# A change to a kernel

A Trainium2 kernel in raw Bass. Each change is traced through the code before it is run; then its result is given, and at the end why.

## The inputs

From the reference program:

~~~python
D_MODEL = 1024
BATCH = 1
SEQ = 256
DEPTH = 2
DEC_BATCH = 8
DEC_SEQ = 4
PAST_LEN = 1024
PAGE_SIZE = 128
HEAD_DIM = 64
MIX_W = D_MODEL
CONV_CH = MIX_W // 4
CONV_WIDTH = 31
ATTN_GROUPS = ((128, 1), (512, 4), (2048, 16))
HEADS_PER_GROUP = (MIX_W - CONV_CH) // 2 // HEAD_DIM // len(ATTN_GROUPS)
ATTN_HEADS = HEADS_PER_GROUP * len(ATTN_GROUPS)
ATTN_W = ATTN_HEADS * HEAD_DIM
ATTN_SCALE = HEAD_DIM ** -0.5
RWKV_HEADS = (MIX_W - CONV_CH - ATTN_W) // HEAD_DIM
RWKV_W = RWKV_HEADS * HEAD_DIM
LORA_DECAY = 64
LORA_AAA = 64
LORA_GATE = 128
LNX_EPS = 64e-5
ROPE_THETA = 10000.0
MEM_TOKENS = 256
XATTN_HEADS = 4
XATTN_HEAD_DIM = D_MODEL // XATTN_HEADS
D_FF = 2816
NORM_EPS = 1e-6
A_COLS = 2 * CONV_CH
B_COLS = 3 * ATTN_W
C_COLS = 3 * RWKV_W + LORA_DECAY + LORA_AAA + LORA_GATE
IN_COLS = A_COLS + B_COLS + C_COLS
F32 = jnp.float32
kernel_name = 'hymba_conv_dilated_rwkv7_macaron_step'
~~~

The reference program's inputs, by name, type and shape:

~~~text
x_prompt: float32 [1, 256, 1024]
x_sample: float32 [8, 4, 1024]
cache_conv: float32 [2, 8, 30, 256]
cache_win1_k: float32 [2, 8, 128, 2, 64]
cache_win1_v: float32 [2, 8, 128, 2, 64]
cache_win2_k: float32 [2, 8, 512, 2, 64]
cache_win2_v: float32 [2, 8, 512, 2, 64]
cache_win3_k: float32 [2, 8, 1024, 2, 64]
cache_win3_v: float32 [2, 8, 1024, 2, 64]
state_shift: float32 [2, 8, 1408]
state_wkv: float32 [2, 8, 6, 64, 64]
cache_mem_k: float32 [2, 8, 256, 4, 256]
cache_mem_v: float32 [2, 8, 256, 4, 256]
mem_prompt: float32 [1, 256, 1024]
ffn1_norm: float32 [2, 1024]
ffn1_w_gate: float32 [2, 1024, 2816]
ffn1_w_up: float32 [2, 1024, 2816]
ffn1_w_down: float32 [2, 2816, 1024]
mix_norm: float32 [2, 1024]
w_in: float32 [2, 1024, 3072]
w_out: float32 [2, 1024, 1024]
conv_w: float32 [2, 31, 256]
conv_b: float32 [2, 256]
conv_ln_g: float32 [2, 256]
conv_ln_b: float32 [2, 256]
rwkv_shift_mix: float32 [2, 1408]
rwkv_w0: float32 [2, 384]
rwkv_w_up: float32 [2, 64, 384]
rwkv_a0: float32 [2, 384]
rwkv_a_up: float32 [2, 64, 384]
rwkv_g_up: float32 [2, 128, 384]
rwkv_k_k: float32 [2, 384]
rwkv_k_a: float32 [2, 384]
rwkv_r_k: float32 [2, 6, 64]
rwkv_lnx_g: float32 [2, 384]
rwkv_lnx_b: float32 [2, 384]
xattn_norm: float32 [2, 1024]
mem_norm: float32 [2, 1024]
xattn_w_q: float32 [2, 1024, 1024]
xattn_w_kv: float32 [2, 1024, 2048]
xattn_w_o: float32 [2, 1024, 1024]
ffn2_norm: float32 [2, 1024]
ffn2_w_gate: float32 [2, 1024, 2816]
ffn2_w_up: float32 [2, 1024, 2816]
ffn2_w_down: float32 [2, 2816, 1024]
final_norm: float32 [1024]
~~~

## The kernel

This version passes the check below. Parts that the changes do not touch are left out, as marked.

~~~python
from contextlib import ExitStack
import numpy as np
import concourse.bass as bass
from concourse import mybir
F32 = mybir.dt.float32
F32R = mybir.dt.float32r
ALU = mybir.AluOpType
ACT = mybir.ActivationFunctionType
AX_X = mybir.AxisListType.X
P = 128
DEPTH, D_MODEL, D_FF = 2, 1024, 2816
TP, DEC_BATCH, DEC_SEQ = 256, 8, 4
TS = DEC_BATCH * DEC_SEQ
T = TP + TS
PAST_LEN = 1024
MEM = 256
KT = D_MODEL // P
FT = D_FF // P
HD = 64
TAPS = 31
HIST = TAPS - 1
GROUPS = ((128, 1), (512, 4), (2048, 16))
G = len(GROUPS)
CACHED = tuple(min(w, PAST_LEN) for w, _ in GROUPS)
ATTN_SCALE, X_SCALE = HD ** -0.5, 256 ** -0.5
NORM_EPS, CONV_EPS, LNX_EPS = 1e-6, 1e-5, 64e-5
HALF_DECAY = 0.5 * float(np.exp(-0.5))
NEG = -1e30
J = 3
LEVELS = (2, 4, 8, 16, 32, 64)
K_BANKS = (1, 2, 3, 6, 0, 7)
V_BANKS = (6, 7, 6, 7, 0, 1, 2, 3)
IN_CUT = (18, 20)
# ... lines 34 to 39 stand in the diff
K_EARLY = 4
PRESUM = {"mix": 4, "xattn": KT - 1, "ffn2": KT - 1}
STAGES = (("ffn1", 33), ("in", 12), ("wink", 4), ("winv", 4), ("out", 4), ("q", 4), ("kv", 8),
          ("memk", 8), ("memv", 8), ("o", 4), ("ffn2", 33))
UNIT = SLAB // 2
# ... lines 45 to 50 stand in the diff
for _i in range(MEMK_EARLY):
    ORDER.remove(("memk", _i))
    ORDER.insert(ORDER.index(("kv", _i + K_EARLY // 2)) + 1, ("memk", _i))
SLAB_AT = {key: n for n, key in enumerate(ORDER)}
NSLAB = len(ORDER)
UNITS, NUNIT, UNIT_OF_SLAB = {}, 0, {}
for _n, (_name, _i) in enumerate(ORDER):
    if _name not in CACHES:
        UNITS.setdefault(_name, NUNIT)
        UNIT_OF_SLAB[_n] = NUNIT
        NUNIT += 2
def kv_unit(i):
    return UNIT_OF_SLAB[SLAB_AT["kv", i // 2]] + i % 2
SLAB_OF_UNIT = {u + half: (n, half) for n, u in UNIT_OF_SLAB.items() for half in range(2)}
RUN_ENDS = (UNITS["out"], UNITS["o"], NUNIT)
ROUNDS = NSLAB // NSLOT
REST = NSLAB - ROUNDS * NSLOT
ARENA = 23910
NSTORE = 9
PAR, NPAR = {}, 0
for _name, _n in (("ffn1", 8), ("mix", 8), ("xattn", 8), ("mem", 8), ("ffn2", 8), ("final", 8), ("conv_w", 2 * TAPS),
                  ("conv_b", 2), ("conv_g", 2), ("conv_beta", 2), ("shift", NC_TILES), ("w0", J), ("a0", J),
                  ("k_k", J), ("k_a", J), ("r_k", J), ("lnx_g", J), ("lnx_b", J), ("state_shift", NC_TILES * 8),
                  ("lora", 2 * J * P)):
    PAR[_name] = NPAR
    NPAR += _n
CON, NCON = {}, 0
for _name, _n in (("ident", P), ("ones", P), ("heads", P), ("turn", P), ("cos", T), ("sin", T), ("mask", 2 * G * TP),
                  ("mask_s", G * (P + TS)), ("level1", 2 * P), ("levels", len(LEVELS) * P), ("strict", P), ("upper", P),
                  ("s_masks", 6 * TS), ("s_batch", DEC_BATCH), ("scan", J * T)):
    CON[_name] = NCON
    NCON += _n
def constants():
    c = np.zeros((P, NCON), np.float32)
    def put(name, a, rows=P):
        a = np.asarray(a, np.float32).reshape(rows, -1)
        c[:rows, CON[name]:CON[name] + a.shape[1]] = a
    i = np.arange(P)
    put("ident", np.eye(P))
    put("ones", np.ones((P, P)))
    put("heads", i[:, None] // HD == i[None] // HD)
# ... lines 92 to 97 left out
    pos = np.concatenate([np.arange(TP), np.tile(PAST_LEN + np.arange(DEC_SEQ), DEC_BATCH)]).astype(np.float32)
# ... lines 99 to 108 left out
    ms = np.full((DEC_BATCH, 2, DEC_SEQ, G, P + TS), NEG)
    key = np.arange(P)
    for b in range(DEC_BATCH):
        for t in range(DEC_SEQ):
# ... lines 113 to 115 left out
            ms[b, :, t, 0, P + DEC_SEQ * b:P + DEC_SEQ * b + t + 1] = 0
            ms[b, :, t, 1:, P + DEC_SEQ * b + t] = 0
# ... lines 118 to 125 left out
    same = (t // DEC_SEQ == s // DEC_SEQ)
    small = [level(1), level(2), level(1).T, same & (t < s), same & (t <= s), same & (t <= s)]
    put("s_masks", np.concatenate([m[:TS, :TS] for m in small], 1), rows=TS)
    put("s_batch", i[:TS, None] // DEC_SEQ == np.arange(DEC_BATCH)[None], rows=TS)
    keep = np.ones((P, J, T))
    keep[:, :, 0:TP:P] = 0
    keep[:, :, TP::DEC_SEQ] = 0
# ... lines 133 to 150 left out
    def value(self, l, name):
        return l * self.total + (self.total + (self.known.get(name, 1) if self.known else 1))
# ... lines 153 to 156 left out
def program(nc, x_in, mem_in, stream, small, consts, conv_hist, wkv_in, copies, outs, known=None):
    (y_out, conv_out, kv_out, shift_out, wkv_p_out, wkv_s_out, memk_out, memv_out) = outs
    known = known or {}
    with ExitStack() as ctx:
# ... lines 161 to 164 left out
        bank = [ctx.enter_context(nc.psum_tensor(f"bank{i}", [P, 512], F32)) for i in range(8)]
# ... lines 166 to 181 left out
        arena = sb("arena", [P, ARENA])
# ... lines 183 to 221 left out
        qz_own = qz.rearrange("p k (b c) -> p k b c", b=DEC_BATCH)[:, :, :, 0:DEC_SEQ]
        xstat = take(4, 9)
        pz = qx.rearrange("p k t -> p (k t)")[:, 0:2 * DEC_BATCH * 132].rearrange("p (k c) -> p k c", k=2)
        pz_own = pz.rearrange("p k (b c) -> p k b c", b=DEC_BATCH)[:, :, :, 0:P] \
            .rearrange("p k b (h c) -> p k h b c", h=4)[:, :, :, :, 0:DEC_SEQ]
        top[0] = 0
        xs = take(NC_TILES, T)
        qkv = take(3 * G, T)
        up = take(2, HIST + TP)
        us = take(2, DEC_BATCH * (HIST + DEC_SEQ))
# ... lines 232 to 238 left out
        shift_o = take(NC_TILES, 1 + DEC_BATCH)
        base2 = top[0]
        f = take(NC_TILES, 1 + TP + DEC_BATCH * (1 + DEC_SEQ))
        wid = 1 + TP + DEC_BATCH * (1 + DEC_SEQ)
        ld, cl, w_c, w_p, w_i = (take(J, T) for _ in range(5))
# ... lines 244 to 278 left out
        us4 = us.rearrange("p a (b t) -> p a b t", b=DEC_BATCH)
        f_p = f[:, :, 0:1 + TP]
        f_s = f[:, :, 1 + TP:].rearrange("p c (b t) -> p c b t", b=DEC_BATCH)
        def bt(ap):
            return ap.rearrange("p (b t) -> p b t", t=DEC_SEQ)
        tensor_done, vector_done, scalar_done = sem("tensor_done"), sem("vector_done"), sem("scalar_done")
# ... lines 285 to 292 left out
        stored = sem("stored")
        copied = sem("copied")
        TL, VL, SL, PL = (Line(s, known.get(n)) for s, n in ((tensor_done, "t"), (vector_done, "v"), (scalar_done, "s"),
                                                             (pool_done, "p")))
# ... lines 297 to 321 left out
        def _(pool):
# ... lines 323 to 328 left out
            pool.wait_ge(con_landed, 32)
            for l in range(DEPTH):
                n_stores[0] = 0
                PL.begin_layer()
                def presum(tag):
                    for k in range(1, PRESUM[tag]):
                        pool.wait_ge(scalar_done, SL.value(l, (tag, "sq", k)))
                        if k > 1:
                            pool.wait_ge(pool_done, PL.value(l, (tag, "added", k - 1)))
                        PL.done(nc.gpsimd.tensor_tensor(sq[:, 0, :], sq[:, 0, :], sq[:, k, :], ALU.add), (tag, "added", k))
                presum("mix")
                pool.wait_ge(vector_done, VL.value(l, ("ffn1", "x", 1)))
                pool.wait_ge(tensor_done, TL.value(l, ("ffn1", "down", 1)))
                pool.dma_start(us4[:, :, :, 0:HIST], conv_hist[l]).then_inc(layer_landed, 16)
                pool.wait_ge(vector_done, VL.value(l, ("glu", 1)))
                par = par_all[:, l, :]
                def products(tap):
                    for ch in range(2):
                        w = par[:, PAR["conv_w"] + ch * TAPS + tap:PAR["conv_w"] + ch * TAPS + tap + 1]
                        bias = par[:, PAR["conv_b"] + ch:PAR["conv_b"] + ch + 1]
                        out = prod[:, tap % 2, ch, :] if tap else ycv[:, ch, :]
                        for o, i in ((out[:, 0:TP], up[:, ch, tap:tap + TP]), (bt(out[:, TP:T]), us4[:, ch, :, tap:tap + DEC_SEQ])):
                            if tap:
                                p_ = nc.gpsimd.tensor_scalar(o, i, w, None, ALU.mult)
                            else:
                                p_ = nc.gpsimd.tensor_scalar(o, i, w, bias, ALU.mult, ALU.add)
                            PL.done(p_)
                    PL.done(p_, ("products", tap))
                products(0)
                products(1)
                for tap in range(1, TAPS):
                    if tap + 1 < TAPS:
                        if tap > 1:
                            pool.wait_ge(pool_done, PL.value(l, ("summed", tap - 1)))
                        products(tap + 1)
                    pool.wait_ge(pool_done, PL.value(l, ("products", tap)))
                    if tap > 1:
                        pool.wait_ge(pool_done, PL.value(l, ("summed", tap - 1)))
                    PL.done(nc.gpsimd.tensor_tensor(ycv, ycv, prod[:, tap % 2], ALU.add), ("summed", tap))
                store(conv_out[l, :, :, 0:HIST], up[:, :, TP:TP + HIST], "conv_p")
                store(conv_out[l, :, :, HIST:].rearrange("p a (b t) -> p a b t", b=DEC_BATCH)[:, 0],
                      us4[:, 0, :, DEC_SEQ:], "conv_s0")
                store(conv_out[l, :, :, HIST:].rearrange("p a (b t) -> p a b t", b=DEC_BATCH)[:, 1],
                      us4[:, 1, :, DEC_SEQ:], "conv_s1")
                store(shift_out[l], shift_o, "shift")
                pool.wait_ge(vector_done, VL.value(l, "roped"))
                pool.wait_ge(scalar_done, SL.value(l, ("in", IN_TILES - 1)))
                store(kv_out[l], qkv[:, G:3 * G, :], "kv")
                pool.wait_ge(vector_done, VL.value(l, ("state", 1)))
                store(wkv_p_out[l], st, "wkv_p")
                pool.wait_ge(vector_done, VL.value(l, "wkv_s"))
                store(wkv_s_out[l], wkv_s, "wkv_s")
                pool.wait_ge(vector_done, VL.value(l, "rwkv_out"))
                pool.dma_start(memx, mem_in).then_inc(mem_landed, 16)
                presum("xattn")
                pool.wait_ge(scalar_done, SL.value(l, ("kx", KT - 1)))
                store(memk_out[l], kx, "memk")
                pool.wait_ge(scalar_done, SL.value(l, ("vx", 7)))
                store(memv_out[l], vx, "memv")
                presum("ffn2")
            assert n_stores[0] == NSTORE
            pool.wait_ge(vector_done, VL.value(DEPTH - 1, ("final", "h", KT - 1)))
            pool.dma_start(y_out, h[:]).then_inc(stored, 16)
            pool.wait_ge(stored, 16 * (NSTORE * DEPTH + 1))
        def landed(l, n):
            s = n % NSLOT
            per = ROUNDS + (s < REST)
            return slab_landed[s], l * (16 * per) + 16 * (n // NSLOT + 1)
        def raw_unit(u):
            n, half = SLAB_OF_UNIT[u]
            return slots[:, n % NSLOT, half * UNIT:(half + 1) * UNIT]
        def next_unit(u):
            return u + NW if all(not u < end <= u + NW for end in RUN_ENDS) else None
        def unit_head(u):
            return u // 2
        def sample_out(a):
            return a[:, :, TP:T].rearrange("p (h a) c -> p a h c", a=2)
        def head_columns():
            return bank[4][:, 0:2 * P].rearrange("p (a h c) -> p a h c", a=2, h=4)
        def reached(l, line, name):
            return line.sem, line.value(l, name)
        def store_value(l, name):
            return l * (16 * NSTORE) + 16 * store_known.get(name, 1)
        @block.tensor
        def _(pe):
            pe.sem_inc(tensor_done, TL.total)
            pe.wait_ge(start_landed, 32)
            mm = nc.tensor.matmul
            for l in range(DEPTH):
# ... lines 418 to 426 left out
                def split(u, k):
                    pe.wait_ge(vector_done, VL.value(l, ("lo", u)))
                    return tuple(w[:, u % NW, :].rearrange("p (k c) -> p k c", k=k) for w in (w_hi, w_lo))
# ... lines 430 to 442 left out
                def ffn(tag):
                    sum_squares(tag)
                    for t in range(FT):
                        gb, ub = (t % 2) * 2, (t % 2) * 2 + 1
                        claim(gb, (VL, (tag, "gated", t)))
                        claim(ub, (VL, (tag, "hid", t)))
                        for b, o in ((gb, 0), (ub, 1)):
                            u = UNITS[tag] + 2 * t + o
                            hi, lo_ = split(u, KT)
                            for k in range(KT):
                                if t == 0 and o == 0:
                                    pe.wait_ge(vector_done, VL.value(l, (tag, "h_lo", k)))
                                i = mm3(bank[b][:, 0:T], (hi[:, k, :], lo_[:, k, :]), (h_hi[:, k, :], h_lo[:, k, :]),
                                        k == 0, k == KT - 1)
                            TL.done(i, ("unit", u))
                            TL.done(i, (tag, "up" if o else "gate", t))
                    for q in range(2 * FT):
                        half, t = divmod(q, FT)
                        u = UNITS[tag] + 2 * FT + q // 2
                        if q % 2 == 0:
                            hi, lo_ = split(u, 2)
                        if half == 0:
                            pe.wait_ge(vector_done, VL.value(l, (tag, "hid_lo", t)))
                        for d in range(4):
                            b = 4 + d if half == 0 else d
                            if t == 0:
                                claim(b, (VL, (tag, "x", half)))
                            s_ = slice(d * P, (d + 1) * P)
                            i = mm3(bank[b][:, 0:T], (hi[:, q % 2, s_], lo_[:, q % 2, s_]), (hid_hi[:, t, :], hid_lo[:, t, :]),
                                    t == 0, t == FT - 1)
                        if q % 2 == 1:
                            TL.done(i, ("unit", u))
                        if t == FT - 1:
                            TL.done(i, (tag, "down", half))
                def columns(tag, first, tiles, src, src_name, banks, reader):
                    for t in tiles:
                        b = banks[t % len(banks)]
                        claim(b, reader(t))
                        hi, lo_ = split(first + t, KT)
                        for k in range(KT):
                            if t == 0:
                                pe.wait_ge(*reached(l, *src_name(k)))
                            i = mm3(bank[b][:, 0:src[0].shape[2]], (hi[:, k, :], lo_[:, k, :]), (src[0][:, k, :], src[1][:, k, :]),
                                    k == 0, k == KT - 1)
                        TL.done(i, ("unit", first + t))
                        TL.done(i, (tag, "cols", t))
# ... lines 489 to 495 stand in the diff
                def project(tiles):
                    columns("in", UNITS["in"], tiles, (h_hi, h_lo), lambda k: (VL, ("mix", "h_lo", k)), range(7), in_reader)
                project(range(IN_CUT[0]))
                lora = par_all[:, l, PAR["lora"]:PAR["lora"] + 2 * J * P]
                pe.wait_ge(scalar_done, SL.value(l, "lo_tanh"))
                pe.wait_ge(vector_done, VL.value(l, "lo_gate"))
                for kind, rows, off, src in ((0, slice(0, 64), 0, tmp[0:64, 0, :]), (1, slice(64, P), 0, xs[64:P, C_LO, :]),
                                             (2, slice(0, P), J * P, xs[:, C_G, :])):
                    for j in range(J):
                        b = (kind * J + j) % 7
                        claim(b, (SL, ("lora", kind, j)))
                        i = mm(bank[b][:, 0:T], lora[rows, off + j * P:off + (j + 1) * P], src, start=True, stop=True)
                        TL.done(i, ("lora", kind, j))
                project(range(IN_CUT[0], IN_CUT[1]))
                for j in range(J):
                    claim(j, (SL, ("kk_norm", j)))
                    pe.wait_ge(scalar_done, SL.value(l, "kk_sq"))
                    TL.done(mm(bank[j][:, 0:T], heads, tmp[:, j, :], start=True, stop=True), ("kk_ss", j))
                project(range(IN_CUT[1], IN_TILES))
                for j in range(J):
                    claim(3 + j, (SL, ("bonus", j)))
                    pe.wait_ge(vector_done, VL.value(l, ("rkr", J - 1)))
                    TL.done(mm(bank[3 + j][:, 0:T], heads, oT[:, j, :], start=True, stop=True), ("bonus", j))
                def vt(j, ct):
                    return xs[:, C_V + j, ct * P:(ct + 1) * P] if ct < 2 else xs[:, C_V + j, TP:T]
                def tile(a, j, ct):
                    return a[:, j, ct * P:(ct + 1) * P] if ct < 2 else a[:, j, TP:T]
                def hh_rows(a, hh):
                    return a[hh * HD:(hh + 1) * HD]
                pair_of = ((a_p, b_p), (b_p, a_p), (k_p, a_p), (b_p, r_p), (k_p, r_p))
                def pair(ct, kind, banks):
                    for hh in range(2):
                        claim(banks[hh], (VL, ("pair", ct, kind, hh)))
                        for j in range(J):
                            i = mm(bank[banks[hh]][:, j * P:(j + 1) * P], hh_rows(tile(pair_of[kind][0], j, ct), hh),
                                   hh_rows(tile(pair_of[kind][1], j, ct), hh), start=True, stop=True)
                        TL.done(i, ("pair", ct, kind, hh))
                def token_rows(ct, kind, b):
                    claim(b, (SL, ("tok", ct, kind)))
                    for j in range(J):
                        s_ = vt(j, ct) if kind == 2 else tile((b_p, k_p)[kind], j, ct)
# ... lines 537 to 619 left out
                for m in range(len(LEVELS)):
# ... lines 621 to 627 left out
                    elif m == 3:
# ... lines 629 to 664 left out
                for j in range(J):
                    for b_ in range(DEC_BATCH):
                        col = TP + b_ * DEC_SEQ
                        for hh in range(2):
                            i = mm(bank[5][hh * HD:(hh + 1) * HD, j * TS + b_ * DEC_SEQ:j * TS + (b_ + 1) * DEC_SEQ],
                                   hh_rows(wkv_s[:, j, b_], hh), hh_rows(a_p[:, j, col:col + DEC_SEQ], hh), start=True, stop=True)
# ... lines 671 to 709 left out
                for j in range(J):
# ... lines 711 to 716 left out
                    for b_ in range(DEC_BATCH):
                        col = TP + b_ * DEC_SEQ
                        for hh in range(2):
                            i = mm(bank[4][hh * HD:(hh + 1) * HD, j * TS + b_ * DEC_SEQ:j * TS + (b_ + 1) * DEC_SEQ],
                                   hh_rows(wkv_s[:, j, b_], hh), hh_rows(r_p[:, j, col:col + DEC_SEQ], hh), start=False,
# ... lines 722 to 733 left out
                def conv_sum(step):
# ... lines 735 to 739 left out
                    for ch in range(2):
                        i = mm(bank[7][:, 0:T], ones, (ycv if step == "mean" else yc2)[:, ch, :], start=ch == 0, stop=ch == 1)
# ... lines 742 to 792 left out
                def cache_scores(pair):
# ... lines 794 to 797 left out
                    for b_ in (2 * pair, 2 * pair + 1):
# ... lines 799 to 801 left out
                        for t in range(DEC_SEQ):
# ... lines 803 to 845 left out
                for b_ in range(DEC_BATCH):
# ... lines 847 to 851 left out
                    for t in range(DEC_SEQ):
# ... lines 853 to 860 left out
                for part in (0, 1):
                    for t in range(NW):
                        hi, lo_ = split(UNITS["out"] + t, KT)
# ... lines 864 to 871 left out
                        if part:
                            TL.done(i, ("unit", UNITS["out"] + t))
                            TL.done(i, ("out", "cols", t))
                columns("out", UNITS["out"], range(NW, KT), (h_hi, h_lo), lambda k: (VL, "attn_lo"), range(7),
# ... lines 876 to 883 left out
                columns("q", UNITS["q"], range(KT), (h_hi, h_lo), lambda k: (VL, ("xattn", "h_lo", k)), range(7), lambda t: (SL, ("qx", t)))
# ... lines 885 to 967 left out
                columns("o", UNITS["o"], range(KT), (ox_hi, ox_lo), lambda k: (VL, "oxs_lo"),
# ... lines 969 to 976 left out
        def _(act):
# ... lines 978 to 980 left out
            for l in range(DEPTH):
# ... lines 982 to 984 left out
                def split(u):
                    if u is None:
                        return
                    act.wait_ge(*landed(l, SLAB_OF_UNIT[u][0]))
                    if u >= NW:
                        act.wait_ge(tensor_done, TL.value(l, ("unit", u - NW)))
                    else:
                        held = max(v for v in range(NUNIT) if v % NW == u % NW)
                        act.wait_ge(tensor_done, TL.value_before(l, ("unit", held)))
                    copy(w_hi[:, u % NW, :], raw_unit(u), ("hi", u))
                def square(tag, src, n, k, out=sq):
                    SL.done(fn(out[:, k, 0:n], src[:, k, 0:n], ACT.Square), (tag, "sq", k))
                def root(tag, rs_, n):
                    SL.done(fn(warm, con[:, CON["ones"]:CON["ones"] + 1], ACT.Sqrt))
                    act.wait_ge(tensor_done, TL.value(l, (tag, "ss")))
                    SL.done(fn(rs_[:, 0:n], bank[7][:, 0:n], ACT.Sqrt, bias=NORM_EPS, scale=1.0 / D_MODEL), (tag, "rms"))
                def rms(tag, src, rs_, n, ready, between=lambda: None, hi=None, meanwhile=lambda k: None):
                    for k in range(KT):
                        if tag == "mix" and k < 4:
                            continue
                        ready(k)
                        square(tag, src, n, k)
                    between()
                    root(tag, rs_, n)
                    if hi is not None:
                        for k in range(KT):
                            meanwhile(k)
                            act.wait_ge(vector_done, VL.value(l, (tag, "h", k)))
                            copy(hi[:, k, 0:n], h[:, k, 0:n], (tag, "h_hi", k))
                def ffn(tag, ready, between=lambda: None):
                    first = UNITS[tag]
                    rms(tag, x, rs, T, ready, between, h_hi)
                    for t in range(FT):
                        act.wait_ge(tensor_done, TL.value(l, (tag, "gate", t)))
                        if t >= 2:
                            act.wait_ge(vector_done, VL.value(l, (tag, "gated", t - 2)))
                        SL.done(fn(th[:, t % 2, :], bank[(t % 2) * 2][:, 0:T], ACT.Tanh, scale=0.5), (tag, "tanh", t))
                        split(next_unit(first + 2 * t))
                        split(next_unit(first + 2 * t + 1))
                        act.wait_ge(vector_done, VL.value(l, (tag, "hid", t)))
                        copy(hid_hi[:, t, :], hid[:, t, :], (tag, "hid_hi", t))
                    for u in range(first + 2 * FT, first + 3 * FT):
                        split(next_unit(u))
                        if tag == "ffn1" and u == first + 2 * FT + FT // 2 + 3:
                            act.wait_ge(vector_done, VL.value(l, (tag, "x", 0)))
                            for k in range(4):
                                square("mix", x, T, k)
# ... lines 1032 to 1043 stand in the diff
                    elif t in (12, 14):
# ... lines 1045 to 1051 stand in the diff
                SL.done(fn(tmp[:, 1, :], xs[:, C_G, :], ACT.Tanh, scale=0.5), "g_tanh")
                SL.done(fn(tmp[0:64, 0, :], xs[0:64, C_LO, :], ACT.Tanh), "lo_tanh")
                for t in range(IN_CUT[0] - 2, IN_CUT[0]):
                    project(t)
                act.wait_ge(vector_done, VL.value(l, "halves"))
                for kind in range(3):
                    for j in range(J):
                        b = (kind * J + j) % 7
                        act.wait_ge(tensor_done, TL.value(l, ("lora", kind, j)))
                        if kind == 2:
                            copy(gz[:, j, :], bank[b][:, 0:T], ("lora", kind, j))
                        else:
                            SL.done(fn((ld, aa)[kind][:, j, :], bank[b][:, 0:T], ACT.Tanh, scale=0.5,
                                       bias=halves[:, kind * J + j:kind * J + j + 1]), ("lora", kind, j))
                act.wait_ge(vector_done, VL.value(l, "kk"))
                SL.done(fn(tmp, kk, ACT.Square), "kk_sq")
                for t in range(IN_CUT[0], IN_CUT[1]):
                    project(t)
                for j in range(J):
                    act.wait_ge(tensor_done, TL.value(l, ("kk_ss", j)))
                    SL.done(fn(tmp[:, j, :], bank[j][:, 0:T], ACT.Sqrt), ("kk_norm", j))
                project(IN_CUT[1])
                act.wait_ge(vector_done, VL.value(l, "centred"))
                SL.done(fn(w_c, cl, ACT.Exp), "w_c")
                SL.done(fn(w_i, cl, ACT.Exp, scale=-1.0), "w_i")
                act.wait_ge(vector_done, VL.value(l, "before"))
                SL.done(fn(w_p, ld, ACT.Exp), "w_p")
                SL.done(fn(wmid1, mids[:, :, 1:2], ACT.Exp), "w_mid")
                for t in range(IN_CUT[1] + 1, IN_TILES):
                    project(t)
                for j in range(J):
                    act.wait_ge(tensor_done, TL.value(l, ("bonus", j)))
                    copy(bon[:, j, :], bank[3 + j][:, 0:T], ("bonus", j))
                act.wait_ge(vector_done, VL.value(l, "primed"))
                act.dma_start(wkv_s, wkv_in[l]).then_inc(wkv_landed, 16)
                def token_rows(ct, kind, b):
                    act.wait_ge(tensor_done, TL.value(l, ("tok", ct, kind)))
                    copy(tok[:, kind], bank[b][:, 0:J * P], ("tok", ct, kind))
                for m in range(len(LEVELS)):
                    for ct in range(2):
                        for hh in range(2):
# ... lines 1093 to 1175 left out
                for u in range(NW):
                    split(UNITS["out"] + u)
# ... lines 1178 to 1182 left out
                for hh in range(2):
                    r_ = slice(hh * HD, (hh + 1) * HD)
                    o4 = bank[5][r_, 0:G * 64].rearrange("p (g b h t) -> p g b h t", g=G, b=DEC_BATCH, h=2)
                    for g in range(G):
                        copy(bt(h[r_, 2 + g, TP:T]), o4[:, g, :, hh, :], "s_attn" if (hh, g) == (1, G - 1) else None)
                act.wait_ge(scalar_done, SL.value(l, "s_attn"))
                copy(h_hi[:, 2:2 + G, :], h[:, 2:2 + G, :], "attn_hi")
                def out_done(k):
                    if k:
                        split(next_unit(UNITS["out"] + k - 1))
                    act.wait_ge(vector_done, VL.value(l, ("x_out", k)))
                def memory_keys(t):
                    act.wait_ge(tensor_done, TL.value(l, ("k", "cols", t)))
                    copy(kx[:, t, :], bank[K_BANKS[t % 6]][:, 0:MEM], ("kx", t))
                    split(next_unit(kv_unit(t)))
                act.wait_ge(stored, store_value(l, "wkv_s"))
                rms("xattn", x, rs, T, out_done, lambda: split(next_unit(UNITS["out"] + KT - 1)), h_hi,
# ... lines 1200 to 1202 left out
                for t in range(KT):
                    act.wait_ge(tensor_done, TL.value(l, ("q", "cols", t)))
# ... lines 1205 to 1207 left out
                    copy(qz_own[:, t], bt(bank[t % 7][:, TP:T]), ("qx", t))
                    split(next_unit(UNITS["q"] + t))
# ... lines 1210 to 1216 left out
                for n in range(4):
                    xexp(2 * n)
                    split(next_unit(kv_unit(KT + 2 * n)))
# ... lines 1220 to 1224 left out
                    split(next_unit(kv_unit(KT + 2 * n + 1)))
# ... lines 1226 to 1248 left out
                split(UNITS["o"])
                act.wait_ge(tensor_done, TL.value(l, "oxsT"))
                copy(sample_out(ox_hi), head_columns(), "oxs_hi")
                for u in range(1, NW):
                    split(UNITS["o"] + u)
                def ready2(k):
                    if k:
                        split(next_unit(UNITS["o"] + k - 1))
# ... lines 1257 to 1259 left out
                ffn("ffn2", ready2, lambda: split(next_unit(UNITS["o"] + KT - 1)))
# ... lines 1261 to 1263 left out
        def _(dve):
# ... lines 1265 to 1268 left out
            cp = nc.vector.tensor_copy
            for l in range(DEPTH):
# ... lines 1271 to 1279 left out
                def split(u):
                    if u is not None:
                        dve.wait_ge(scalar_done, SL.value(l, ("hi", u)))
                        low(w_lo[:, u % NW, :], raw_unit(u), w_hi[:, u % NW, :], ("lo", u))
                def normalise(tag, src, dst, rs_, n, parts=None, meanwhile=lambda k: None):
                    dve.wait_ge(scalar_done, SL.value(l, (tag, "rms")))
                    D(nc.vector.reciprocal(rs_[:, 0:n], rs_[:, 0:n]))
                    settle()
                    for k in range(KT + 1):
                        meanwhile(k)
                        if k < KT:
                            D(stt(dst[:, k, 0:n], src[:, k, 0:n], pr(tag, k), rs_[:, 0:n], ALU.mult, ALU.mult), (tag, "h", k))
                        if k and parts:
                            dve.wait_ge(scalar_done, SL.value(l, (tag, "h_hi", k - 1)))
                            low(parts[1][:, k - 1, 0:n], dst[:, k - 1, 0:n], parts[0][:, k - 1, 0:n], (tag, "h_lo", k - 1))
                def ffn(tag):
                    first = UNITS[tag]
                    normalise(tag, x, h, rs, T, (h_hi, h_lo))
                    for t in range(FT):
                        dve.wait_ge(scalar_done, SL.value(l, (tag, "tanh", t)))
                        D(stt(th2[:, t % 2, :], th[:, t % 2, :], 1.0, bank[(t % 2) * 2][:, 0:T], ALU.add, ALU.mult),
                          (tag, "gated", t))
                        split(next_unit(first + 2 * t))
                        settle()
                        dve.wait_ge(tensor_done, TL.value(l, (tag, "up", t)))
                        D(tt(hid[:, t, :], th2[:, t % 2, :], bank[(t % 2) * 2 + 1][:, 0:T], ALU.mult), (tag, "hid", t))
                        split(next_unit(first + 2 * t + 1))
                        dve.wait_ge(scalar_done, SL.value(l, (tag, "hid_hi", t)))
                        low(hid_lo[:, t, :], hid[:, t, :], hid_hi[:, t, :], (tag, "hid_lo", t))
                    for half in range(2):
                        for u in range(first + 2 * FT + half * FT // 2, first + 2 * FT + (half + 1) * FT // 2):
                            split(next_unit(u))
                        dve.wait_ge(tensor_done, TL.value(l, (tag, "down", half)))
                        for d in range(4):
                            k = 4 * half + d
                            D(stt(x[:, k, :], bank[4 + d if half == 0 else d][:, 0:T], 0.25, x[:, k, :], ALU.mult, ALU.add),
                              (tag, "x", half) if d == 3 else None)
                for u in range(NW):
                    split(u)
                ffn("ffn1")
                dve.wait_ge(con_landed, 32)
                D(ts(halves, par[:, PAR["w0"]:PAR["w0"] + 2 * J], 0.5, None, ALU.mult), "halves")
                normalise("mix", x, h, rs, T, (h_hi, h_lo))
                D(nc.vector.memset(f_p[:, :, 0:1], 0.0))
                D(cp(f_s[:, :, :, 0], par[:, PAR["state_shift"]:PAR["state_shift"] + NC_TILES * 8]
# ... lines 1325 to 1353 stand in the diff
                    D(ts(kk[:, j, :], xs[:, C_K + j, :], pr("k_k", j), None, ALU.mult), "kk" if j == J - 1 else None)
                split(next_unit(UNITS["in"] + 16))
                split(next_unit(UNITS["in"] + 17))
                for j in range(J):
                    dve.wait_ge(scalar_done, SL.value(l, ("lora", 0, j)))
                D(ts(ld, ld, -HALF_DECAY, -HALF_DECAY, ALU.mult, ALU.add))
                settle()
                fl = lambda a: a.rearrange("p j t -> p (j t)")
                D(nc.vector.tensor_tensor_scan(fl(cl), c("scan", J * T), fl(ld), 0.0, ALU.mult, ALU.add))
                settle()
                for ct in range(2):
                    D(cp(mids[:, :, ct:ct + 1], cl[:, :, ct * P + 63:ct * P + 64]))
                settle()
                for ct in range(2):
                    for j in range(J):
                        D(ts(cl[:, j, ct * P:(ct + 1) * P], cl[:, j, ct * P:(ct + 1) * P], mids[:, j, ct:ct + 1], None, ALU.subtract),
                          "centred" if (ct, j) == (1, J - 1) else None)
                settle()
                D(tt(ld, cl, ld, ALU.subtract), "before")
                split(next_unit(UNITS["in"] + IN_CUT[0]))
                split(next_unit(UNITS["in"] + IN_CUT[0] + 1))
                for j in range(J):
                    dve.wait_ge(scalar_done, SL.value(l, ("lora", 1, j)))
                D(ts(aa, aa, 0.5, 0.5, ALU.mult, ALU.add))
                settle()
                for j in range(J):
                    D(ts(a_p[:, j, :], aa[:, j, :], -1.0, pr("k_a", j), ALU.add, ALU.mult))
                settle()
                D(stt(k2, a_p, 1.0, k2, ALU.add, ALU.mult))
                settle()
                for j in range(J):
                    D(stt(oT[:, j, :], xs[:, C_R + j, :], pr("r_k", j), k2[:, j, :], ALU.mult, ALU.mult), ("rkr", j))
                split(next_unit(UNITS["in"] + IN_CUT[1]))
                for j in range(J):
                    dve.wait_ge(scalar_done, SL.value(l, ("kk_norm", j)))
                D(ts(tmp, tmp, 1e-12, None, ALU.max))
                settle()
                D(nc.vector.reciprocal(tmp, tmp))
                settle()
                D(tt(kk, kk, tmp, ALU.mult))
                settle()
# ... lines 1395 to 1398 left out
                D(tt(b_p, b_p, w_i, ALU.mult), "primed")
                D(tt(k_p, k2, w_i, ALU.mult))
# ... lines 1401 to 1403 left out
                D(cp(wend[:, :, 1:2], w_c[:, :, TP - 1:TP]))
                D(cp(wend[:, :, 2:], w_c[:, :, TP + DEC_SEQ - 1:T:DEC_SEQ]))
# ... lines 1406 to 1410 left out
                def pair(ct, kind, banks):
                    for hh in range(2):
                        src = j3(bank[banks[hh]][:, 0:J * P])
                        dve.wait_ge(tensor_done, TL.value(l, ("pair", ct, kind, hh)))
                        if kind == 0:
                            D(cp(lab[ct][:, hh], bank[banks[hh]][:, 0:J * P]))
                            D(tt(j3(tm[ct][:, hh]), src, b3(c("level1", P)), ALU.mult), ("pair", ct, kind, hh))
                        elif kind == 1:
# ... lines 1419 to 1478 left out
                for hh in range(2):
                    r_ = slice(hh * HD, (hh + 1) * HD)
                    for g in range(G):
                        D(cp(q5[r_, g, :, hh, :], bt(qkv[r_, g, TP:T])), "qbd" if (hh, g) == (1, G - 1) else None)
# ... lines 1483 to 1514 left out
                for ch in range(2):
                    D(stt(ycv[:, ch, :], bank[7][:, 0:T], -1.0 / 256, ycv[:, ch, :], ALU.mult, ALU.add),
                      "conv_mean" if ch else None)
# ... lines 1518 to 1525 left out
                for ch in range(2):
                    D(tt(ycv[:, ch, :], ycv[:, ch, :], yc2[:, 0, :], ALU.mult))
                settle()
                for ch in range(2):
                    D(ts(ycv[:, ch, :], ycv[:, ch, :], pr("conv_g", ch), pr("conv_beta", ch), ALU.mult, ALU.add),
                      "conv_norm" if ch else None)
# ... lines 1532 to 1593 left out
                for u in range(NW):
                    split(UNITS["out"] + u)
# ... lines 1596 to 1598 left out
                for t in range(KT):
                    if t:
                        split(next_unit(UNITS["out"] + t - 1))
                    dve.wait_ge(tensor_done, TL.value(l, ("out", "cols", t)))
# ... lines 1603 to 1605 left out
                split(next_unit(UNITS["out"] + KT - 1))
                normalise("xattn", x, h, rs, T, (h_hi, h_lo), lambda k: split(next_unit(kv_unit(k // 4))) if k in (0, 4) else None)
                for t in range(2, K_EARLY):
                    split(next_unit(kv_unit(t)))
                for t in range(KT):
                    split(next_unit(UNITS["q"] + t))
                for t in range(K_EARLY, KT):
                    split(next_unit(kv_unit(t)))
# ... lines 1614 to 1633 left out
                for u in range(8):
                    if u % 2 == 0 and u < 6:
                        row_max(u // 2 + 1)
                    split(next_unit(kv_unit(KT + u)))
# ... lines 1638 to 1645 left out
                split(UNITS["o"])
                dve.wait_ge(scalar_done, SL.value(l, "oxs_hi"))
                low(sample_out(ox_lo), head_columns(), sample_out(ox_hi), "oxs_lo")
                for u in range(1, NW):
                    split(UNITS["o"] + u)
                for t in range(KT):
                    if t:
                        split(next_unit(UNITS["o"] + t - 1))
                    dve.wait_ge(tensor_done, TL.value(l, ("o", "cols", t)))
                    b = (5, 6, 7, 0, 1, 2, 3)[t % 7]
                    D(tt(x[:, t, :], bank[b][:, 0:T], x[:, t, :], ALU.add), ("x_o", t))
                split(next_unit(UNITS["o"] + KT - 1))
# ... lines 1658 to 1667 left out
def pack_ffn(i, l, tag):
    gate, up = (i[tag + n][l].reshape(D_MODEL, FT, P) for n in ("_w_gate", "_w_up"))
    both = pack_columns(np.stack([gate, up], 2).reshape(D_MODEL, 2 * D_FF))
# ... lines 1671 to 1679 left out
def pack_layer(i, l):
# ... lines 1681 to 1694 left out
    return np.stack([parts[name][n] for name, n in ORDER])
def pack_small(i, l):
    c0 = in_order()[:NC_TILES * P] - 1664
    def cols(v):
        return v.reshape(-1, P).T
    lora = np.concatenate([np.concatenate([i["rwkv_w_up"][l], i["rwkv_a_up"][l]], 0), i["rwkv_g_up"][l]], 1)
    parts = [cols(i["ffn1_norm"][l]), cols(i["mix_norm"][l]), cols(i["xattn_norm"][l]), cols(i["mem_norm"][l]),
             cols(i["ffn2_norm"][l]), cols(i["final_norm"]), i["conv_w"][l].reshape(TAPS, 2, P).transpose(2, 1, 0).reshape(P, -1),
             cols(i["conv_b"][l]), cols(i["conv_ln_g"][l]), cols(i["conv_ln_b"][l]), cols(i["rwkv_shift_mix"][l][c0]),
             cols(i["rwkv_w0"][l]), cols(i["rwkv_a0"][l]), cols(i["rwkv_k_k"][l]), cols(i["rwkv_k_a"][l]),
             cols(i["rwkv_r_k"][l].reshape(-1)), cols(i["rwkv_lnx_g"][l]), cols(i["rwkv_lnx_b"][l]),
             i["state_shift"][l][:, c0].reshape(DEC_BATCH, NC_TILES, P).transpose(2, 1, 0).reshape(P, -1), lora]
# ... lines 1707 to 1710 left out
def pack(inputs):
    i = {k: np.asarray(v) for k, v in inputs.items()}
    s = i["state_wkv"].reshape(DEPTH, DEC_BATCH, J, 2, HD, HD)
    arrays = {
# ... lines 1715 to 1719 left out
        "conv_hist": i["cache_conv"].reshape(DEPTH, DEC_BATCH, HIST, 2, P).transpose(0, 4, 3, 1, 2),
# ... lines 1721 to 1726 left out
SHAPES_OUT = {
    "y": (P, KT, T), "conv": (DEPTH, P, 2, HIST + DEC_BATCH * HIST), "kv": (DEPTH, P, 2 * G, T),
    "shift": (DEPTH, P, NC_TILES, 1 + DEC_BATCH), "wkv_p": (DEPTH, P, J * P), "wkv_s": (DEPTH, P, J, DEC_BATCH, HD),
    "memk": (DEPTH, P, KT, MEM), "memv": (DEPTH, P, 2, D_MODEL),
}
def build(nc, arrays, known):
# ... lines 1733 to 1735 left out
    for g in (1, 2, 3):
        for n in "kv":
            size = (CACHED[g - 1] - DEC_SEQ) * P
            dst = nc.dram_tensor(f"out_win{g}{n}", (DEPTH, DEC_BATCH, size), F32, kind="ExternalOutput").ap()
            copies.append((ap[f"win{g}{n}"][:, :, DEC_SEQ * P:], dst))
    return program(nc, ap["x_in"], ap["mem_in"], ap["stream"], ap["small"], ap["consts"], ap["conv_hist"], ap["wkv_in"],
                   copies, tuple(outs.values()), known)
def unpack(r):
    B, L = DEC_BATCH, DEPTH
    y = r["out_y"].transpose(2, 1, 0).reshape(T, D_MODEL)
    conv = r["out_conv"].transpose(0, 3, 2, 1).reshape(L, HIST + B * HIST, 256)
    kv = r["out_kv"].reshape(L, 2, HD, 2, G, T).transpose(3, 4, 0, 5, 1, 2)
    shift = r["out_shift"].transpose(0, 3, 2, 1).reshape(L, 1 + B, NC_TILES * P)
    c0 = in_order()[:NC_TILES * P] - 1664
# ... lines 1750 to 1757 left out
    for g in range(G):
        for n in range(2):
# ... lines 1760 to 1763 left out
            wins_s.append(np.concatenate([old, new[:, TP:].reshape(L, B, DEC_SEQ, 2, HD)], 2))
    memk = r["out_memk"].transpose(0, 3, 2, 1).reshape(L, 1, MEM, 4, 256)
    memv = r["out_memv"].transpose(0, 2, 1, 3).reshape(L, 1, MEM, 4, 256)
    out = (y[:TP].reshape(1, TP, D_MODEL), y[TP:].reshape(B, DEC_SEQ, D_MODEL), conv[:, None, :HIST], *wins_p,
           shift_ref[:, :1], states(r["out_wkv_p"].reshape(L, P, J, 1, P)), memk, memv,
           conv[:, HIST:].reshape(L, B, HIST, 256), *wins_s, shift_ref[:, 1:],
# ... lines 1770 to 1780 left out
~~~

## The check

Each version is built for the chip and then run in the instruction-level simulator with its race detector on. The run must end, and the outputs must be finite and agree with the reference within bounds. A version can fail by a data race, a semaphore race, a deadlock, NaN or inf, wrong values, a read of memory that it has not written, or a refusal by the build. The simulator fills memory that was never written with NaN and refuses most reads of bytes that still belong to an earlier tile.

## Change 1, to the kernel above

~~~diff
--- before.py
+++ after.py
@@ -34,6 +34,7 @@
 C_LO, C_G, C_K, C_R, C_V = 0, 1, 2, 5, 8
 NC_TILES = 11
 IN_TILES = 24
+IN_SEQ = (10, 11, 12, 13, 14, 15, *range(10), *range(16, IN_TILES))
 SLAB = 2048
 NSLOT = 4
 MEMK_EARLY = 6
@@ -45,6 +46,8 @@
 NW = 3
 CACHES = ("wink", "winv", "memk", "memv")
 ORDER = [(_name, _i) for _name, _n in STAGES for _i in range(_n)]
+_first = ORDER.index(("in", 0))
+ORDER[_first:_first + IN_TILES // 2] = [("in", _t // 2) for _t in IN_SEQ[::2]]
 for _i in range(K_EARLY // 2):
     ORDER.remove(("kv", _i))
     ORDER.insert(ORDER.index(("q", 0)), ("kv", _i))
@@ -489,7 +492,8 @@
                 ffn("ffn1")
                 pe.wait_ge(con_landed, 32)
                 sum_squares("mix")
-                def in_reader(t):
+                def in_reader(n):
+                    t = IN_SEQ[n]
                     if t in (11, 13):
                         return VL, ("glu", (t - 11) // 2)
                     return SL, ("in", t)
@@ -1032,12 +1036,12 @@
                 ffn("ffn1", lambda k: act.wait_ge(vector_done, VL.value_before(l, ("ffn2", "x", 1))),
                     lambda: [split(u) for u in range(NW)])
                 rms("mix", x, rs, T, lambda k: act.wait_ge(vector_done, VL.value(l, ("ffn1", "x", k // 4))), hi=h_hi)
-                def project(t):
-                    b = t % 7
+                def project(n):
+                    t, b = IN_SEQ[n], n % 7
                     if t in (11, 13):
-                        split(next_unit(UNITS["in"] + t))
+                        split(next_unit(UNITS["in"] + n))
                         return
-                    act.wait_ge(tensor_done, TL.value(l, ("in", "cols", t)))
+                    act.wait_ge(tensor_done, TL.value(l, ("in", "cols", n)))
                     if t < NC_TILES:
                         copy(f_p[:, t, 1:], bank[b][:, 0:TP])
                         copy(f_s[:, t, :, 1:], bt(bank[b][:, TP:T]), ("in", t))
@@ -1045,7 +1049,7 @@
                         SL.done(fn(w_i[:, (t - 12) // 2, :], bank[b][:, 0:T], ACT.Tanh, scale=0.5), ("in", t))
                     else:
                         copy(qkv[:, t - 15, :], bank[b][:, 0:T], ("in", t))
-                    split(next_unit(UNITS["in"] + t))
+                    split(next_unit(UNITS["in"] + n))
                 for t in range(IN_CUT[0] - 2):
                     project(t)
                 act.wait_ge(vector_done, VL.value(l, "shift_out"))
@@ -1325,29 +1329,31 @@
                      .rearrange("p (c b) -> p c b", b=DEC_BATCH)))
                 D(nc.vector.memset(up[:, :, 0:HIST], 0.0))
                 settle()
-                for t in range(NC_TILES):
+                def shifted(t):
                     dve.wait_ge(scalar_done, SL.value(l, ("in", t)))
                     D(tt(xs[:, t, 0:TP], f_p[:, t, 0:TP], f_p[:, t, 1:], ALU.subtract))
                     D(tt(bt(xs[:, t, TP:T]), f_s[:, t, :, 0:DEC_SEQ], f_s[:, t, :, 1:], ALU.subtract))
                     settle()
                     D(stt(xs[:, t, 0:TP], xs[:, t, 0:TP], pr("shift", t), f_p[:, t, 1:], ALU.mult, ALU.add))
                     D(stt(bt(xs[:, t, TP:T]), bt(xs[:, t, TP:T]), pr("shift", t), f_s[:, t, :, 1:], ALU.mult, ALU.add), ("xs", t))
-                    split(next_unit(UNITS["in"] + t))
-                D(cp(shift_o[:, :, 0:1], f_p[:, :, TP:TP + 1]))
-                D(cp(shift_o[:, :, 1:], f_s[:, :, :, DEC_SEQ]), "shift_out")
-                for ch in range(2):
-                    split(next_unit(UNITS["in"] + 11 + 2 * ch))
+                def gated_unit(ch, n):
                     dve.wait_ge(scalar_done, SL.value(l, ("in", 12 + 2 * ch)))
                     D(ts(w_i[:, ch, :], w_i[:, ch, :], 0.5, 0.5, ALU.mult, ALU.add))
                     settle()
-                    b = 11 + 2 * ch
-                    dve.wait_ge(tensor_done, TL.value(l, ("in", "cols", b)))
+                    dve.wait_ge(tensor_done, TL.value(l, ("in", "cols", n)))
                     if ch == 0:
                         dve.wait_ge(layer_landed, 16 * l + 16)
-                    D(tt(up[:, ch, HIST:], w_i[:, ch, 0:TP], bank[b % 7][:, 0:TP], ALU.mult))
-                    D(tt(us4[:, ch, :, HIST:], bt(w_i[:, ch, TP:T]), bt(bank[b % 7][:, TP:T]), ALU.mult), ("glu", ch))
-                    split(next_unit(UNITS["in"] + 12 + 2 * ch))
-                split(next_unit(UNITS["in"] + 15))
+                    D(tt(up[:, ch, HIST:], w_i[:, ch, 0:TP], bank[n % 7][:, 0:TP], ALU.mult))
+                    D(tt(us4[:, ch, :, HIST:], bt(w_i[:, ch, TP:T]), bt(bank[n % 7][:, TP:T]), ALU.mult), ("glu", ch))
+                for n in range(IN_CUT[0] - 2):
+                    t = IN_SEQ[n]
+                    if t < NC_TILES:
+                        shifted(t)
+                    elif t in (12, 14):
+                        gated_unit((t - 12) // 2, n - 1)
+                    split(next_unit(UNITS["in"] + n))
+                D(cp(shift_o[:, :, 0:1], f_p[:, :, TP:TP + 1]))
+                D(cp(shift_o[:, :, 1:], f_s[:, :, :, DEC_SEQ]), "shift_out")
                 dve.wait_ge(scalar_done, SL.value(l, "g_tanh"))
                 D(ts(xs[:, C_G, :], tmp[:, 1, :], 0.5, 0.5, ALU.mult, ALU.add), "lo_gate")
                 for j in range(J):
~~~

### Trace

1. The hunks, in order.
 - A new constant `IN_SEQ` = 10..15, 0..9, 16..23 (24 entries).
 - `ORDER`: the twelve "in" slabs are permuted to 5,6,7,0,1,2,3,4,8..11.
 - PE `in_reader(n)`: maps position n to tile t for the bank-release names; PSUM banks 0..6.
 - ACT `project(n)`: bank n%7, waits ("in","cols",n), writes `f_p`/`f_s`, `w_i` or `qkv` by t.
 - ACT's last `split` is now by n.
 - DVE: one loop over n in 0..15 calls `shifted(t)` or `gated_unit(ch, n-1)`. "glu" now precedes most of "xs", and `shift_o`/"shift_out" comes after the loop. Buffers `xs`, `w_i`, `up`, `us4`, `shift_o`.

2. Slab order. `IN_SEQ[::2]` = 10,12,14,0,2,4,6,8,16,18,20,22. Halved, this is 5,6,7,0,1,2,3,4,8,9,10,11: twelve entries for a slice of twelve. The pairs (10,11), (12,13), (14,15), (0,1) and so on are consecutive in `IN_SEQ`, so position n is half n%2 of the slab at n//2. `UNITS.setdefault` records the first "in" slab met, now ("in",5), so `UNITS["in"] + n` is the unit of position n. `pack_layer` returns `parts[name][n] for name, n in ORDER`, so the streamed weights follow the permutation. The kv and memk moves happen later, outside the slice. The weights match their positions.

3. PE `columns`. `project(range(IN_CUT[0]))` runs n = 0..17. `if t == 0` still fires at position 0, the first trip, so the `h_lo` waits stand. Position 0 uses bank 0 (tile 10), n=1 bank 1 (tile 11), n=3 bank 3 (tile 13), n=7 bank 0 again. The claim at n=7 needs the reader of n=0: `SL, ("in", 10)`, which ACT marks on its `f_s` copy. The claim at n=8 on bank 1 needs ("glu",0), and at n=10 on bank 3 ("glu",1). `gated_unit(0, 1)` reads `bank[1]`, and `gated_unit(1, 3)` reads `bank[3]`. Names and banks agree.

4. Can the new order deadlock over weight slots (NW = 3)? PE n=3 needs the "lo" of position 3, split by DVE at n=0 after `shifted(10)`, which needs ACT's ("in",10), from cols 0. PE n=4 needs DVE's split at n=1, which has no work before it. PE n=5 needs DVE's split at n=2, behind `gated_unit(0,1)`: this waits for ("in",12), ACT's tanh of bank 2 after cols 2, and cols 1. Both come before PE n=5. A middle trip, n=9 (tile 3): ACT copies bank 2, DVE shifts, then splits position 12. At n=15 DVE splits position 18. Positions 16 and 17 were split at n=13 and 14. Every wait points backwards, so there is no cycle here.

5. Does `layer_landed` arrive for an earlier glu? The Pool DMA into `us4[..., 0:HIST]` waits only for ffn1's "x" half 1 and "down" half 1, with `presum("mix")` ahead of it. ACT squares are its input, and these precede the mix norm. Nothing in that chain needs "in" tiles, so the DVE wait at n=2 is met.

6. Early writes. `w_i` is written by ACT at n=2 and 4 where earlier it was written at 12 and 14. It is taken after `f` from the same running offset, so it does not overlap `f`, `xs`, `qkv` or `up`. ACT later reuses `w_i` only behind "centred", long after DVE's glu. `up[:, :, 0:HIST]` is still set before the loop. The first ACT consumers of `xs`, "g_tanh" and "lo_tanh", sit behind the wait on "shift_out", which follows all eleven tiles in the DVE count. These close on that wait.

7. Which Pool work relied on the old DVE order? Pool's wait before the convolution is `pool.wait_ge(vector_done, VL.value(l, ("glu", 1)))`. Formerly DVE issued `D(cp(shift_o[:, :, 1:], ...), "shift_out")` before either glu, so the count for ("glu",1) was larger than that for "shift_out" and covered both `shift_o` copies. Now glu 1 is marked at n=4. Ahead of it on DVE are `shifted(10)`, glu 0 and some splits; `shifted(0)`..`shifted(9)` (n=6..15) and the two `shift_o` copies come after. The count for glu 1 is reached with `shift_o` unwritten.

8. Is there another wait before the read? Pool's sequence after glu 1 is `products(0)`, `products(1)`, then taps 1..30. Each waits on `pool_done` for "products" or "summed" values, which are Pool's own. Then come stores "conv_p", "conv_s0", "conv_s1" and `store(shift_out[l], shift_o, "shift")`. The next cross-engine waits, "roped" and ("in", IN_TILES-1), come after that store. The body of `store` is left out; its visible arguments are a destination, a source and a store name, and every other store whose source needs a producer has an explicit wait printed just before it ("roped", ("state",1), "wkv_s", ("kx",...)). No printed line gives the shift store one.

9. Does execution order save it? Pool and DVE are separate instruction streams; the Trainium skill's architecture page says engines run in parallel and synchronise only through semaphores. Thirty taps on Pool may well take longer than ten shifted tiles, so the bytes may come out right. Length of work is no order, though. The DMA read of `shift_o` (11 x 9 values per partition) and DVE's two writes have no happens-before path in either layer. For layer 0 a fast Pool would read unwritten or older arena bytes. This is a data race on SBUF.

10. Remaining places. "conv_p", "conv_s0" and "conv_s1" read `up` and `us4`, finished by glu 0 and 1, still covered by the ("glu",1) wait. The "kv" store keeps its own waits. Pool now writes `ycv` and `prod` while `f` is still being read. Their allocations are in left-out lines, so that overlap stays open and is not relied upon.

11. Weighing. Slab order, banks, names and slot flow agree, and no deadlock shows. The one fault followed to the end is the Pool store of `shift_o`, which lost the order it took from glu 1 following "shift_out". A race detector that looks for an ordering path should report it, on layer 0. Wrong or NaN data is only possible, not certain. The forecast is a data race; the main doubt is the unseen body of `store`.

Verdict before the run: it fails with a data race (chance of passing: 9 in 100).

### Result

The version failed with a data race.

~~~text
RaceCondition: Single-core race (core 0)
READ(arena) without proper synchronization with prior op WRITE(arena) which is DVE instruction #248, but this READ is only synchronized with DVE instructions through #195. The current op is SDMA packets on SWDGE queue 0 (qPoolDynamic) engines 0,1,2,3,4,5,6,7,8,9,10,11,12,13,14,15 (#4 on engine 0).
Prior Instruction I-17490 : DVE TensorCopy out=[dt.float32@arena_set+12099:[[23910, 128], [9, 11]]] in=[dt.float32@arena_set+12454:[[23910, 128], [297, 11]]]  update:S[vector_done]++1
Current Instruction I-826 :  PL DMACopy out=[dt.float32@out_shift_set:[[99, 128], [1, 99]]] in=[dt.float32@arena_set+12099:[[23910, 128], [1, 99]]] queue=qPoolDynamic mode=Copy oob_is_err=True cce_op=AluOpType.bypass single_packet=False ant_dge_precooked=False  update:S[stored]+=16
~~~

## Trying a fix

Step 7 found this fault and step 8 found no printed wait against it. SDMA's READ at arena 12099 is the `shift_o` store; DVE #248 is the first `shift_o` copy, while the read is ordered only through DVE #195. Pool must wait for "shift_out", which also covers the second copy, right before that store.

~~~diff
--- before.py
+++ after.py
@@ -374,4 +374,5 @@
                 store(conv_out[l, :, :, HIST:].rearrange("p a (b t) -> p a b t", b=DEC_BATCH)[:, 1],
                       us4[:, 1, :, DEC_SEQ:], "conv_s1")
+                pool.wait_ge(vector_done, VL.value(l, "shift_out"))
                 store(shift_out[l], shift_o, "shift")
                 pool.wait_ge(vector_done, VL.value(l, "roped"))
~~~

The wait covers both `shift_o` copies in each layer. DVE reaches "shift_out" without needing this store of the same layer, and "roped" comes later, so no cycle appears. Counts of `stored`, Pool marks and arena space are unchanged. The open risk is an overlap of `ycv` or `prod` with `f` in left-out lines. Pool's taps precede the reported read, and no race was raised on them, so a pass is likely. Chance of passing: 88 in 100.

The patched version passed the check.

The run confirms that the race on `shift_o` is gone and that no other showed; the patched version was not run on a chip. The patch cures the fault and keeps the earlier gated units, Pool's early convolution and the new slab order. The three conv stores stay ahead of the new wait. No other printed store needs the same mend.

## Why change 1 failed

A wait on a count does not order what the other engine marks after that count. Before the change both copies into `shift_o` stood ahead of ("glu", 1) on DVE, so Pool's wait for that mark covered them without naming them. The Trainium skill's architecture page says engines run in parallel and synchronise only through semaphores, so a chip has nothing else to hold the DMA back and could store stale bytes if Pool arrived first.

The trace in hindsight. The forecast was right, and steps 7 and 8 decided it. Step 8 left the body of `store` open; the message settles that it supplies no DVE wait that covers the first `shift_o` copy. Step 10 left open an overlap of `ycv` and `prod` with `f`, whose allocations are left out; the patched version still starts the convolution at ("glu", 1) and passes, so the checker has no objection there. One sentence of step 8 says too much: the three conv stores also need a producer and have no wait printed just before them, but rest on the earlier wait for ("glu", 1), as step 10 says.

To carry over. When work on one engine is reordered and a counting semaphore marks its progress, list for every wait on that semaphore the earlier reads and writes which its count used to cover and no longer does. Then check that each later access which conflicts with one of them is still ordered after it, by a wait for a mark on it or after it, or by a chain through another engine.
